# A change to a kernel

A Trainium2 kernel in raw Bass. Each change is traced through the code before it is run; then its result is given, and at the end why.

## The inputs

From the reference program:

~~~python
D_MODEL = 1024
BATCH = 1
SEQ = 256
DEPTH = 2
CHUNK = 64
Q_BLOCK = 128
LN_EPS = 1e-5
SB_HEADS = 8
SB_HEAD_DIM = 64
SB_WIDTH = SB_HEADS * SB_HEAD_DIM
RET_HEADS = 4
RET_HEAD_DIM = 128
RET_WIDTH = RET_HEADS * RET_HEAD_DIM
EVEN_IN = 3 * SB_WIDTH + 4 * RET_WIDTH
EVEN_MIX = SB_WIDTH + RET_WIDTH
DIFF_HEADS = 8
DIFF_HEAD_DIM = 64
DIFF_V_DIM = 2 * DIFF_HEAD_DIM
DIFF_QK = DIFF_HEADS * 2 * DIFF_HEAD_DIM
DIFF_VW = DIFF_HEADS * DIFF_V_DIM
ODD_IN = 2 * DIFF_QK + DIFF_VW
N_GROUPS = 4
EXPERTS_PER_GROUP = 8
N_EXPERTS = N_GROUPS * EXPERTS_PER_GROUP
TOP_K = 2
EXPERT_FF = 512
MOE_BLOCK = 128
N_EVEN = (DEPTH + 1) // 2
N_ODD = DEPTH // 2
GRID_W = 64
CTX_LEN = 256
N_MIXERS = 4
EPS = 1e-6
ROPE_THETA = 10000.0
NEG_INF = -1e30
HEAD_DIM = 64
D_FF = -(-(8 * D_MODEL) // (3 * 256)) * 256
SWA_HEADS = D_MODEL // HEAD_DIM
SWA_KV_HEADS = 4
SWA_WINDOW = 128
NA_HEADS = D_MODEL // HEAD_DIM
NA_KH = 8
NA_KW = 16
NA_QCB = 16
NA_SLAB = 2 * NA_KW
MLA_HEADS = 16
MLA_NOPE = 64
def setup_inputs(seed=0):
    out = dict(first_inputs(seed))
    for name, value in second_inputs(seed + 1).items():
        if name != "x":
            out[name + "_2"] = value
    return out
def setup_inputs(seed=0):
    import zlib
    import numpy as np
    out = dict(_drawn_inputs(seed))
    spreads = {}
    factors = {'b_ada': 2.813,
     'ret_gn_g': 8.0,
     'lambda_q1': 3.441,
     'lambda_k1': 5.108,
     'lambda_q2': 3.379,
     'lambda_k2': 4.735,
     'diff_subln_g': 8.0,
     'moe_b_group': 8.0,
     'moe_b_router': 5.877,
     'b_ada_2': 4.385,
     'g_mix_2': 8.0,
     'g_ffn_2': 2.67,
     'swa_g_q_2': 8.0,
     'swa_g_k_2': 8.0,
     'swa_sink_2': 8.0,
     'na_g_q_2': 8.0,
     'na_g_k_2': 8.0,
     'na_rpb_2': 8.0}
    for name, (base, spread) in spreads.items():
        noise = np.random.default_rng([zlib.crc32(name.encode()), seed]).standard_normal(out[name].shape)
        drawn = base * np.exp(spread * noise) if base else spread * noise
        out[name] = __import__('jax').numpy.asarray(drawn.astype(out[name].dtype))
    for name, factor in factors.items():
        out[name] = (out[name] * factor).astype(out[name].dtype)
    return out
~~~

## The kernel

This version passes the check below. Parts that the changes do not touch are left out, as marked.

~~~python
from contextlib import ExitStack
import numpy as np
import concourse.bass as bass
from concourse import mybir
F32 = mybir.dt.float32
I32 = mybir.dt.int32
ALU = mybir.AluOpType
ACT = mybir.ActivationFunctionType
AX_X = mybir.AxisListType.X
P = 128
D = 1024
KT = D // P
S = 256
# ... lines 14 to 26 left out
LAMBDA_INIT = 0.8 - 0.6 * float(np.exp(-0.3))
# ... lines 28 to 160 left out
def build(nc, a, out):
    ctx = ExitStack()
    with ctx:
        def sb(name, shape, dt=F32):
            return ctx.enter_context(nc.sbuf_tensor(name, shape, dt))
        def sem(name):
            return ctx.enter_context(nc.semaphore(name))
# ... lines 168 to 179 left out
        tiny = sb("tiny", [P, 96])
# ... lines 181 to 185 left out
        bank = [ctx.enter_context(nc.psum_tensor(f"bank{i}", [P, 512], F32)) for i in range(8)]
# ... lines 187 to 189 left out
        def C(name, i=0, n=None):
            lo, hi = COLS[name]
            return cols[:, lo + i:hi if n is None else lo + i + n]
        first = res[:, 1].rearrange("p k s -> p (k s)")
        decay = first[:, 0:1536].rearrange("p (h w) -> p h w", w=384)
        after = first[:, 1920:2048]
        ident, ones = K("ident"), K("ones")
        dist = K("sbmask")
        x = res[:, 0]
        o1 = u[:, 1]
        both = lambda t, k: t[:, :, k, :]
# ... lines 201 to 233 left out
        dsq = X(0, 8, S)
        dr = W(0, 8, S)
# ... lines 236 to 286 left out
        bank_of, nth, ahead = [], [], []
# ... lines 288 to 304 left out
        def job(name, tiles, sources=(), release=None):
            tile0[name] = state["t"]
            slot0[name] = len(loads)
            for _ in range(tiles):
                new_tile(state["x"][state["at"] % len(state["x"])])
                state["at"] += 1
            for i, src in enumerate(sources):
                by_tile = release is None or i == len(sources) - 1
                new_load(src, ("tile", state["t"] - 1) if by_tile else ("down", release + i + 1))
# ... lines 314 to 332 left out
        def context_sources(kind, i):
            def pair(name, g):
                return (name, g), a[name][g, 0].rearrange("p (k n) -> p k n", n=2 * P)
            if kind == "q":
                return pair("ctx_qkv", i // 2)
            if kind in ("k", "v"):
                return pair("ctx_qkv", 4 if kind == "k" else 5)
            if kind == "out":
                return pair("ctx_out", i // 2)
            if kind in ("gate", "up"):
                return pair("ctx_gate_up", (i + FFT * (kind == "up")) // 2)
# ... lines 344 to 348 left out
            if kind == "k3":
                return pair("ctx_kv3", i // 2)
            if kind == "v3":
                return pair("ctx_kv3", 4 + i // 2)
# ... lines 353 to 368 left out
                        ctx_tile("S", i)
# ... lines 370 to 372 left out
                        ctx_tile("T", i - 3)
# ... lines 374 to 461 left out
        for n in range(DIFF_HEADS + 3):
            if n < DIFF_HEADS:
                job(f"dS{n}", 2)
            if n % 2 and n < 8:
                ada_jobs(3, n // 2, n // 2 + 1)
            if 2 <= n < DIFF_HEADS + 2:
                job(f"dT{n - 2}", 1)
# ... lines 469 to 474 stand in the diff
        x_banks(X_BANKS)
        job("ln1a", 2)
        ctx_jobs("ln1a")
        job("route1", 1 + 4)
        ctx_jobs("route1a")
        job("route1c", 1)
# ... lines 481 to 546 left out
        moved = [sem(f"bank{i}_moved") for i in range(8)]
# ... lines 548 to 561 left out
        u_act, u_dve = sem("u_by_act"), sem("u_by_dve")
        x_act = sem("residual_by_act")
        xs_done = sem("residual_scaled")
        sq_act = sem("squares_by_act")
        cent_done = sem("centred_by_dve")
        sb_d, sb_e, sb_sp, sb_a, sb_w = (sem(f"sb_{n}") for n in ("negabs", "log", "softplus", "exponent", "weights"))
        ret_done = sem("retention_ready")
# ... lines 569 to 574 stand in the diff
        route_dve = sem("routing_ready")
        route_act = sem("routing_exponentials")
        info_done = sem("block_table_ready")
        moe = []
        for l in range(2):
            moe.append({n: sem(f"moe{l}_{n}") for n in (
                "selected", "gathered", "xg_by_act", "xg_by_dve", "phase", "silu", "hidden", "turned", "turned_out",
# ... lines 582 to 593 left out
        def is_filled(eng, t):
            eng.wait_ge(filled[bank_of[t]], nth[t])
        def is_moved(eng, t):
            eng.wait_ge(moved[bank_of[t]], nth[t])
        def T(name, i=0):
            return tile0[name] + i
        def B(t):
            return bank[bank_of[t]]
# ... lines 602 to 675 left out
        def _(pe):
            def open_tile(t):
                if ahead[t] is not None:
                    is_moved(pe, ahead[t])
                return B(t)
# ... lines 681 to 730 left out
            def one_tile(t, calls):
                b = open_tile(t)
                for args in calls(b):
                    r = mm(*args)
                r.then_inc(filled[bank_of[t]], 1)
            def ln_sums(name, n_sq):
# ... lines 737 to 741 left out
                for k in range(KT):
# ... lines 743 to 746 left out
                    r = mm(b[:, 0:S], ones, x[:, k], k == 0, k == KT - 1)
# ... lines 748 to 771 left out
            def context_tile(kind, i):
                w = context_weights(kind, i)
                at = P * (i % 2)
                one_tile(ctile[kind, i], lambda o: [
                    (o[:, 0:S], w[:, k, at:at + P], uc[:, k], k == 0, k == KT - 1) for k in range(KT)])
            def context_tokens(kind, i):
                w = context_weights(kind, i)
                at = P * (i % 2)
                one_tile(ctile[kind, i], lambda o: [
# ... lines 781 to 784 left out
            def ctx(*point):
                for kind, i in points[point]:
                    if kind == "rms":
                        o = open_tile(ctile[kind, i])
                        for k in range(KT):
                            pe.wait_ge(c_sq, KT * i + k + 1)
                            r = mm(o[:, 0:S], ones, csq(i, k), k == 0, k == KT - 1)
# ... lines 792 to 800 left out
                    elif kind == "nrm":
                        pe.wait_ge(c_nsq, i + 1)
                        one_tile(ctile[kind, i], lambda o: [(o[:, :], K("blk64"), cnsq(i))])
                    elif kind == "swap":
                        pe.wait_ge(c_nrm, 1)
                        one_tile(ctile[kind, i], lambda o: [(o[:, :], K("swap"), cpair(4))])
                    elif kind == "head":
# ... lines 808 to 812 left out
                        if i < HQ:
# ... lines 814 to 816 left out
                            one_tile(ctile["S", i], lambda o: [
                                (o[:, S * b:S * b + S], cq[at, i // 2, P * b:P * b + P], keys) for b in range(2)])
                        if i % 2 and i >= 5:
                            pair = (i - 5) // 2
                            is_moved(pe, ctile["T", 2 * pair])
                            is_moved(pe, ctile["T", 2 * pair + 1])
                            g = 64 * (pair // 2)
                            one_tile(ctile["O", pair], lambda o: [
# ... lines 825 to 829 left out
                            t = ctile["T", v]
# ... lines 831 to 836 left out
                    elif kind == "out":
                        if i == 0:
                            for pair in range(8):
                                is_moved(pe, ctile["O", pair])
# ... lines 841 to 845 left out
                    elif kind == "down":
# ... lines 847 to 852 left out
                        one_tile(ctile[kind, i], lambda o: [
# ... lines 854 to 859 left out
                    elif kind == "nrm3":
                        pe.wait_ge(c_nsq3, i + 1)
                        one_tile(ctile[kind, i], lambda o: [(o[:, :], K("blk64"), cnsq(i))])
                    elif kind == "v3":
                        context_tokens(kind, i)
            def spread(n):
                pe.wait_ge(spread_done, n + 1)
                for i in range(2):
                    one_tile(T(f"spread{n}", i), lambda o: [(o[:, :], ones, spread_in[n][:, 512 * i:512 * i + 512])])
            def square_sums(t, n_sq, width, squares):
                b = open_tile(t)
                for k in range(KT):
                    pe.wait_ge(sq_act, KT * (n_sq - 1) + k + 1)
                    r = mm(b[:, 0:width], ones, squares(k), k == 0, k == KT - 1)
                r.then_inc(filled[bank_of[t]], 1)
            def even():
# ... lines 876 to 880 left out
                def sb_scores(b):
                    for i in range(4):
# ... lines 883 to 885 left out
                        one_tile(T(f"sbS{b}", i), lambda o: [
                            (o[:, 0:256], sk[:, h // 2, 0:P], sq_pad[:, h]),
                            (o[:, 256:384], sk[:, h // 2, P:S], sq_pad[:, h, P:S])])
                def sb_sums(b):
                    pe.wait_ge(sb_sp, b + 1)
                    pe.wait_ge(first_in, 16)
                    for i in range(4):
                        one_tile(T(f"sbR{b}", i), lambda o: [
                            (o[:, 0:256], after, sb_l[:, i, 0:256], True, False),
                            (o[:, 128:256], ones, sb_l[:, i, 256:384], False, True),
                            (o[:, 256:384], after, sb_l[:, i, 256:384])])
                def sb_values(b):
# ... lines 898 to 900 left out
                    for i in range(2):
                        calls = []
                        t = T(f"sbO{b}", i)
                        o = B(t)
# ... lines 905 to 910 left out
                        one_tile(t, lambda o: calls)
# ... lines 912 to 930 left out
                for h in range(4):
                    one_tile(T("retS", h), lambda o: [
# ... lines 933 to 938 left out
                for h in range(4):
                    is_moved(pe, T("retS", h))
                    one_tile(T("retO", h), lambda o: [
# ... lines 942 to 944 left out
                for h in range(2):
                    is_moved(pe, T("retO", 2 * h + 1))
                    is_moved(pe, T("retO", 2 * h))
                    one_tile(T("retM", h), lambda o: [(o[:, :], ones, ret_o[:, 2 * h:2 * h + 2])])
                ada(2, 6, 8)
                pe.wait_ge(ret_done, 1)
                for h in range(2):
                    one_tile(T("retV", h), lambda o: [(o[:, :], ones, ret_s[:, 2 * h:2 * h + 2])])
# ... lines 953 to 955 left out
                pe.wait_ge(o_done, 1)
# ... lines 957 to 960 left out
                for g in range(2):
                    project(f"out0.{g}", lambda k: o1[:, k], S)
# ... lines 963 to 965 left out
            def odd():
# ... lines 967 to 975 left out
                one_tile(T("lam"), lambda o: [(o[:, 0:2], ones, tiny[:, 0:2])])
# ... lines 977 to 982 left out
                for n in range(DIFF_HEADS + 3):
                    if n < DIFF_HEADS:
                        for m in range(2):
                            q = dq_pad[:, 2 * n + m]
                            one_tile(T(f"dS{n}", m), lambda o: [
# ... lines 988 to 999 left out
                        r.then_inc(filled[bank_of[t]], 1)
                    if n >= 3:
                        h = n - 3
                        is_moved(pe, T(f"dT{h}"))
                        one_tile(T(f"dO{h}"), lambda o: [
                            (o[:, 0:256], dv[:, 0, P * h:P * h + P], daT[:, h % 2, 0:256], True, False),
# ... lines 1006 to 1016 stand in the diff
                    project(f"out1.{g}", normed, S)
                ada_sums(3, "a")
                ln_sums("ln1a", 3)
            def routing(l):
                m = moe[l]
                ctx(f"ln{l}a")
                rhs = modulated(1 + 2 * l)
                pe.wait_ge(wroute_in, 32 * (l + 1))
# ... lines 1025 to 1042 left out
                one_tile(t, lambda o: [
                    (o[:, 0:32], K("before"), ch[:, 0:32]),
                    (o[:, 32:64], K("before"), ch[:, 32:64], True, False),
                    (o[:, 32:64], ones, ch[:, 0:32], False, True),
                    (o[:, 64:96], ones, ch[:, 0:32], True, False),
                    (o[:, 64:96], ones, ch[:, 32:64], False, True)])
# ... lines 1049 to 1138 left out
            def head_sums(L, i):
                pe.wait_ge(nsq_done, NB[L] + i + 1)
                one_tile(NT(L, i), lambda o: [(o[:, 0:S], K("blk64"), nsq(i))])
            def rotate(i):
                pe.wait_ge(nrm_q, i + 1)
                src = wq[:, i] if i < 8 else kx[:, i - 8]
                one_tile(RT(i), lambda o: [(o[:, 0:S], K("rot"), src)])
            def attention(L):
                for n in range(HQ + 4):
                    if n < HQ:
# ... lines 1149 to 1151 left out
                        for far in range(2):
                            for d in range(2):
# ... lines 1154 to 1162 left out
                                r = mm(B(tiles[d])[:, S * far:S * far + S], q[:, P * qb:P * qb + P], keys)
# ... lines 1164 to 1175 left out
                    if n >= 5 and n % 2:
                        pair = (n - 5) // 2
                        for v in (2 * pair, 2 * pair + 1):
# ... lines 1179 to 1181 left out
                        t = T(f"aO{L}.{pair}")
                        o = B(t)
                        for kb in range(4):
                            for j in range(2):
                                v = 2 * pair + j
# ... lines 1187 to 1191 left out
                        one_tile(t, lambda o: calls)
                for pair in range(HQ // 2):
                    is_moved(pe, T(f"aO{L}.{pair}"))
            def ffn(L):
# ... lines 1196 to 1202 left out
                for i in range(FFT // 2):
                    w = slot(slot0[f"down{L}"] + i)
                    for k in range(2):
                        f = 2 * i + k
                        for c in range(8):
                            t = T(f"down{L}", c)
                            r = mm(B(t)[:, 0:S], w[:, k, P * c:P * c + P], hidden[:, f], f == 0, f == FFT - 1)
# ... lines 1210 to 1213 left out
            def second(L):
# ... lines 1215 to 1218 left out
                if L == 2:
                    for g in range(3):
                        w = panel_slots(f"in2.{g}")
                        for kind, i in panels2[g]:
                            if kind == "in":
                                c = P * (i % 4)
                                one_tile(tile2["in", i], lambda o: [
                                    (o[:, 0:S], w(k)[:, c:c + P], ru(k), k == 0, k == KT - 1) for k in range(KT)])
                            elif kind == "v":
                                one_tile(tile2["v", i], lambda o: [
# ... lines 1229 to 1235 left out
                    one_tile(T("kswap"), lambda o: [(o[:, :], K("swap"), kx.rearrange("p a s -> p (a s)"))])
# ... lines 1237 to 1240 left out
                else:
                    for g in range(2):
                        project(f"in3.{g}", ru, S)
                    for g in range(2, 6):
                        w = panel_slots(f"in3.{g}")
                        if g < 4:
                            for i in range(4):
                                one_tile(IT(g, i), lambda o: [
# ... lines 1249 to 1251 left out
                        else:
                            for i in range(2):
                                one_tile(IT(g, i), lambda o: [
# ... lines 1255 to 1283 left out
        def _(act):
# ... lines 1285 to 1287 left out
            def deviation(tile, o, width, n, eps):
                is_filled(act, tile)
                f(o, B(tile)[:, 0:width], ACT.Sqrt, scale=1.0 / n, bias=K(eps)).then_inc(moved[bank_of[tile]], 1)
            def layer_norm(name, which, L):
# ... lines 1292 to 1295 left out
                deviation(T(name, 1), lnrow, S, D, "eps_ln")
                for k in range(KT):
                    cnt["cent"] += 1
                    act.wait_ge(cent_done, cnt["cent"])
                    f(x[:, k], x[:, k], ACT.Identity, bias=C(f"ln{which}_b", KT * L + k, 1)).then_inc(x_act, 1)
# ... lines 1301 to 1312 left out
            def copy_tile(t, o, width, func=ACT.Copy, **kw):
                is_filled(act, t)
                f(o, B(t)[:, 0:width], func, **kw).then_inc(moved[bank_of[t]], 1)
            def ctx(*point):
                for kind, i in points[point]:
# ... lines 1318 to 1326 left out
                    elif kind == "rms":
                        L, half = divmod(4 + i, 2)
                        deviation(ctile[kind, i], crow, S, D, "eps_rms")
# ... lines 1330 to 1343 left out
                    elif kind == "nrm":
# ... lines 1345 to 1353 left out
                        deviation(ctile[kind, i], crn(i), 512, 64, "eps_rms")
                    elif kind == "swap":
                        copy_tile(ctile[kind, i], cks.rearrange("p a s -> p (a s)"), 512)
                    elif kind == "head":
                        if i < HQ:
                            act.wait_ge(c_z, i + 1)
                            sm = tiny[:, 16 + 16 * (i % 4):32 + 16 * (i % 4)]
                            t = ctile["S", i]
                            if i >= 4:
                                is_filled(act, ctile["T", i - 4])
                            elif i == 3:
                                is_filled(act, t)
                            for b in range(2):
                                r = f(cz[i % 4][:, S * b:S * b + S], B(t)[:, S * b:S * b + S], ACT.Exp,
                                      bias=sm[:, 4 + b:5 + b], accum_out=sm[:, 6 + b:7 + b])
                            r.then_inc(moved[bank_of[t]], 1)
                            f(sm[:, 8:10], sm[:, 4:6], ACT.Exp, bias=C("sink", i, 1)).then_inc(c_e, 1)
# ... lines 1371 to 1374 left out
                            copy_tile(ctile["T", v], cpT[:, v % 2].rearrange("p a s -> p (a s)"), 512)
# ... lines 1376 to 1388 left out
                    elif kind == "nrm3":
                        if i >= 2:
                            act.wait_ge(c_nrm3, i - 1)
                        deviation(ctile[kind, i], crn(i), 512, 64, "eps_rms")
# ... lines 1393 to 1398 left out
            def pad_heads(t, o0, o1_):
                is_filled(act, t)
                f(o0, B(t)[:, 0:S], ACT.Identity, scale=K("halfcol")[:, 0:1])
                f(o1_, B(t)[:, 0:S], ACT.Identity, scale=K("halfcol")[:, 1:2]).then_inc(moved[bank_of[t]], 1)
            def even():
# ... lines 1404 to 1408 left out
                for b in range(2):
# ... lines 1410 to 1421 left out
                    for i in range(2):
                        copy_tile(T(f"sbO{b}", i), o1[:, 2 * b + i], S)
                for i in range(4):
                    copy_tile(T("even.6", i), rg[:, i], S, ACT.Silu)
                for h in range(2):
                    deviation(T("retV", h), X(512 * h, 512), 512, P, "eps_ln")
                ctx("even")
                layer_norm("ln0a", 1, 0)
            def odd():
# ... lines 1431 to 1441 left out
                copy_tile(T("lam"), tiny[:, 2:4], 2, ACT.Exp)
                for n in range(DIFF_HEADS + 4):
                    if n < DIFF_HEADS:
                        act.wait_ge(soft_z, n + 1)
                        sm = tiny[:, 16 + 16 * (n % 2):32 + 16 * (n % 2)]
# ... lines 1447 to 1450 left out
                                r = f(z, z, ACT.Exp, bias=sm[:, 4 + c:5 + c], accum_out=sm[:, 8 + c:9 + c])
                        r.then_inc(soft_e, 1)
                    if 2 <= n < DIFF_HEADS + 2:
                        h = n - 2
                        if h >= 2:
                            is_filled(act, T(f"dO{h - 2}"))
                        copy_tile(T(f"dT{h}"), daT[:, h % 2], 384)
# ... lines 1458 to 1464 stand in the diff
                modulate(l, 1)
                ctx(f"ln{l}a")
                for i in range(2):
                    copy_tile(T(f"route{l}", 1 + i), xnat[:, 0, 512 * i:512 * i + 512], 512)
                ctx(f"route{l}a")
                act.wait_ge(route_dve, 2 * l + 1)
                f(route[:, R_EXP:R_EXP + 10], route[:, R_EXP:R_EXP + 10], ACT.Exp).then_inc(route_act, 1)
# ... lines 1472 to 1505 left out
            def rms(L, half, name):
# ... lines 1507 to 1515 left out
                deviation(T(name), X(0, S), S, D, "eps_rms")
# ... lines 1517 to 1521 left out
            def head_norms(L):
# ... lines 1523 to 1535 left out
                if L == 2:
                    for kind, i in steps2:
# ... lines 1538 to 1540 left out
                        elif kind == "nrm":
                            if i >= 2:
                                act.wait_ge(nrm_q, i - 1)
                            deviation(NT(2, i), X(2048 + 512 * (i % 2), S), S, 64, "eps_rms")
                    return
                square(0)
                for i in range(16):
# ... lines 1548 to 1554 left out
                    deviation(NT(L, i), X(2048 + 512 * (i % 2), S), S, 64, "eps_rms")
            def attention(L):
                def exps(q):
# ... lines 1558 to 1560 left out
                    sm = tiny[:, 16 + 16 * (q % 4):32 + 16 * (q % 4)]
                    z = zbuf[L][q % 6]
                    f(z[:, S:2 * S], B(tS)[:, S:2 * S], ACT.Exp, bias=sm[:, 4:5],
                      accum_out=sm[:, 6:7]).then_inc(moved[bank_of[tS]], 1)
                    if L == 2:
                        f(sm[:, 8:9], C("sink", h, 1), ACT.Exp, bias=sm[:, 4:5])
# ... lines 1567 to 1612 left out
        def _(dve):
# ... lines 1614 to 1618 left out
            tt, ts, stt = dve.tensor_tensor, dve.tensor_scalar, dve.scalar_tensor_tensor
            def ada(L, g0, g1):
                for g in range(g0, g1):
# ... lines 1622 to 1625 left out
                    dve.transpose(adaT[:, :], B(t)[:, :]).then_inc(moved[bank_of[t]], 1)
# ... lines 1627 to 1631 left out
            def ada_sums(L, part):
# ... lines 1633 to 1635 left out
                bias = C("b_ada", 48 * L + a0, a1 - a0).unsqueeze(2).broadcast_to([P, a1 - a0, 2])
                tt(mod[:, L, a0:a1], B(t)[:, 0:2 * (a1 - a0)].rearrange("p (a c) -> p a c", c=2), bias,
                   ALU.add).then_inc(moved[bank_of[t]], 1)
# ... lines 1639 to 1641 left out
            def spread(n, at):
                step(tt(spread_in[n].rearrange("p (k m) -> p k m", m=P), ident.unsqueeze(1).broadcast_to([P, KT, P]),
                        cond[:, at:at + KT].unsqueeze(2).broadcast_to([P, KT, P]), ALU.mult))
                dve.tensor_copy(tiny[:, 90:91], tiny[:, 91:92]).then_inc(spread_done, 1)
# ... lines 1646 to 1648 left out
            def dots(L, s0, s1):
                n = {0: 0, 1: 0 if s0 < 8 else 1, 3: 2}[L]
                for i in range(s0, s1):
                    r, count, _, _ = loads[dot_at[L, i]]
                    dve.wait_ge(loaded[r], 16 * count)
                    for c in range(2):
                        w = ring[:, r, D * c:D * c + D]
                        v = dve.tensor_tensor_reduce(out=w, in0=w, in1=spread_in[n], scale=1.0,
                                                     scalar=C("b_ada", 48 * L + 2 * i + c, 1), op0=ALU.mult, op1=ALU.add,
# ... lines 1658 to 1662 left out
            def scales(L, part):
                if L < 2 and part == "b":
                    ts(mod[:, L, 16:24, 0], mod[:, L, 16:24, 0], 1.0, None, ALU.add)
                at, name = (8, "g_mix") if part == "a" else (32, "g_ffn")
                if L < 2:
                    n = 8 if part == "a" else 16
                    r = ts(mod[:, L, at:at + n, 0], mod[:, L, at:at + n, 0], 1.0, None, ALU.add)
                else:
                    g = C(name, KT * (L - 2), KT).unsqueeze(2).broadcast_to([P, KT, 2])
                    w = 1 if (L, part) == (3, "b") else 2
                    r = stt(mod[:, L, at:at + 8, 0:w], mod[:, L, at:at + 8, 0:w], 1.0, g[:, :, 0:w], ALU.add, ALU.mult)
                r.then_inc(mod_done, 1)
                dve.wait_ge(mod_done, MOD_N[L, int(part == "b")])
            def modulate(L, half):
                for k in range(U_DVE):
                    if L or half:
                        dve.wait_ge(x_act, cnt["x"] - KT + k + 1)
                    ts(u[:, 0, k], x[:, k], mod[:, L, 24 * half + 8 + k, 0:1], mod[:, L, 24 * half + k, 0:1],
                       ALU.mult, ALU.add).then_inc(u_dve, 1)
            def copy_tile(t, o, width):
                is_filled(dve, t)
                dve.tensor_copy(o, B(t)[:, 0:width]).then_inc(moved[bank_of[t]], 1)
            def ctx(*point):
                for kind, i in points[point]:
                    if kind == "rms":
                        L, half = divmod(4 + i, 2)
                        invert(ctile[kind, i], crow)
                        for k in range(KT):
                            stt(uc[:, k], hc[:, k], mod[:, L, 24 * half + 8 + k, 1:2], crow, ALU.mult,
                                ALU.mult).then_inc(c_cent, 1)
                    elif kind == "nrm":
                        p = NORM_PAIRS[i]
                        invert(ctile[kind, i], crn(i))
                        g = tiny[:, 8:9] if p < 4 else C("swa_gk")
                        stt(cpair(p), cpair(p), g, crn(i), ALU.mult, ALU.mult).then_inc(c_nrm, 1)
                    elif kind == "head":
                        if i >= 6 and i % 2 == 0:
                            pair = (i - 6) // 2
                            copy_tile(ctile["O", pair], uc[:, pair], S)
                        if 2 <= i < HQ + 2:
                            v = i - 2
                            sm = tiny[:, 16 + 16 * (v % 4):32 + 16 * (v % 4)]
# ... lines 1705 to 1707 left out
                            step(dve.reciprocal(sm[:, 12:14], sm[:, 10:12]))
                            for b in range(2):
                                r = ts(z[:, S * b:S * b + S], z[:, S * b:S * b + S], sm[:, 12 + b:13 + b], None, ALU.mult)
                            r.then_inc(c_p, 1)
                        if i < HQ:
                            t = ctile["S", i]
                            sm = tiny[:, 16 + 16 * (i % 4):32 + 16 * (i % 4)]
                            is_filled(dve, t)
                            step(dve.tensor_reduce(sm[:, 0:2], B(t)[:, :].rearrange("p (b k) -> p b k", b=2), AX_X,
                                                   ALU.max))
                            ts(sm[:, 4:6], sm[:, 0:2], C("sink", i, 1), -1.0, ALU.max, ALU.mult).then_inc(c_z, 1)
                    elif kind == "out":
                        t = ctile[kind, i]
                        is_filled(dve, t)
                        stt(hc[:, i], B(t)[:, 0:S], mod[:, 2, 16 + i, 1:2], hc[:, i], ALU.mult,
                            ALU.add).then_inc(moved[bank_of[t]], 1)
                    elif kind == "up":
# ... lines 1725 to 1727 left out
                        tt(chid[:, i % 4], chid[:, i % 4], B(t)[:, 0:S], ALU.mult).then_inc(moved[bank_of[t]], 1)
                    elif kind == "down":
                        t = ctile[kind, i]
                        is_filled(dve, t)
                        for h in range(2):
# ... lines 1733 to 1735 left out
                            r = stt(hc[:, k], B(t)[:, S * h:S * h + S], mod[:, 2, 40 + k, 1:2], hc[:, k], ALU.mult, ALU.add)
                        r.then_inc(moved[bank_of[t]], 1)
                    elif kind == "nrm3":
                        invert(ctile[kind, i], crn(i))
                        v = nkc[:, 2 * i:2 * i + 2].rearrange("p a s -> p (a s)")
                        stt(v, v, C("na_gk"), crn(i), ALU.mult, ALU.mult).then_inc(c_nrm3, 1)
            def layer_norm(name, which, L):
# ... lines 1743 to 1746 left out
                for k in range(KT):
                    stt(x[:, k], B(t)[:, 0:S], -1.0 / D, x[:, k], ALU.mult, ALU.add).then_inc(cent_done, 1)
                cnt["cent"] += KT
                dve.wait_ge(cent_done, cnt["cent"])
                dve.tensor_copy(tiny[:, 90:91], tiny[:, 91:92]).then_inc(moved[bank_of[t]], 1)
                if name == "ln0a":
                    ada(1, 2, 4)
                invert(T(name, 1), lnrow)
                for k in range(KT):
                    stt(x[:, k], x[:, k], C(f"ln{which}_g", KT * L + k, 1), lnrow, ALU.mult,
# ... lines 1757 to 1759 left out
            def invert(t, v):
                is_moved(dve, t)
                step(dve.reciprocal(v, v))
            def add_mixer(L):
                cnt["xs"] += 1
                dve.wait_ge(xs_done, cnt["xs"])
                for g in range(2):
                    for i in range(4):
                        t, k = T(f"out{L}.{g}", i), 4 * g + i
                        is_filled(dve, t)
                        stt(x[:, k], B(t)[:, 0:S], mod[:, L, 16 + k, 0:1], x[:, k], ALU.mult,
                            ALU.add).then_inc(moved[bank_of[t]], 1)
                    if L == 0 and g == 0:
                        ada_sums(2, "b")
            def even():
                dve.memset(tiny[:, :], 0.0).then_inc(chain_v, 1)
# ... lines 1776 to 1791 left out
                step(ts(tiny[:, 8:9], C("swa_gq"), 0.125, None, ALU.mult))
                step(ts(tiny[:, 9:10], C("na_gq"), 0.125, None, ALU.mult))
# ... lines 1794 to 1796 left out
                def sb_distances(b):
                    if b:
                        is_filled(dve, T("sbO0", 1))
                    for i in range(4):
                        t = T(f"sbS{b}", i)
                        is_filled(dve, t)
                        tt(sb_z[:, i], B(t)[:, 0:384], K("sbmask"), ALU.add).then_inc(moved[bank_of[t]], 1)
                    for i in range(4):
                        is_moved(dve, T(f"sbS{b}", i))
                    step(ts(sb_t, sb_z, 0.0, None, ALU.max))
                    stt(sb_l, sb_t, -2.0, sb_z, ALU.mult, ALU.add).then_inc(sb_d, 1)
# ... lines 1808 to 1810 left out
                def sb_exponents(b):
                    for i in range(4):
                        t = T(f"sbR{b}", i)
                        is_filled(dve, t)
                        tt(sb_z[:, i], sb_z[:, i], B(t)[:, 0:384], ALU.subtract).then_inc(moved[bank_of[t]], 1)
                    for i in range(4):
                        is_moved(dve, T(f"sbR{b}", i))
                    dve.tensor_copy(tiny[:, 90:91], tiny[:, 91:92]).then_inc(sb_a, 1)
# ... lines 1819 to 1845 left out
                for h in range(4):
                    t = T("retS", h)
                    is_filled(dve, t)
                    tt(ret_p[:, h], B(t)[:, 0:384], decay[:, h], ALU.mult).then_inc(moved[bank_of[t]], 1)
# ... lines 1850 to 1854 left out
                for h in range(2):
# ... lines 1856 to 1858 left out
                    stt(v, B(t)[:, :].rearrange("p (a s) -> p a s", a=2), -1.0 / P, v, ALU.mult,
                        ALU.add).then_inc(moved[bank_of[t]], 1)
# ... lines 1861 to 1864 left out
                for h in range(2):
                    invert(T("retV", h), X(512 * h, 512))
                step(tt(ret_o, ret_o, X(0, 4, S), ALU.mult))
                for h in range(4):
                    is_moved(dve, T("even.6", h))
                    r = stt(o1[:, 4 + h], ret_o[:, h], C("ret_g", h, 1), rg[:, h], ALU.mult, ALU.mult)
                r.then_inc(o_done, 1)
                ada(2, 8, 10)
                ctx("even")
                ada(2, 10, 12)
                add_mixer(0)
                layer_norm("ln0a", 1, 0)
            def odd():
# ... lines 1878 to 1884 stand in the diff
                for g in (2, 3):
                    for i in range(4):
                        copy_tile(T(f"odd.{g}", i), dk[:, 4 * (g - 2) + i], S)
                    dots(1, 14 + 5 * (g - 2), 19 + 5 * (g - 2))
                dots_ready(1, "b")
                for i in range(2):
# ... lines 1891 to 1893 left out
                step(tt(tiny[:, 4:5], tiny[:, 3:4], tiny[:, 2:3], ALU.subtract))
                step(ts(tiny[:, 5:6], tiny[:, 4:5], -LAMBDA_INIT, None, ALU.add))
                for n in range(DIFF_HEADS + 2):
                    if n < DIFF_HEADS:
                        sm = tiny[:, 16 + 16 * (n % 2):32 + 16 * (n % 2)]
                        for m in range(2):
                            t = T(f"dS{n}", m)
                            is_filled(dve, t)
                            stt(dz3[n % 3][:, m], dist, -(2.0 ** -(n + 1)), B(t)[:, 0:384], ALU.mult,
                                ALU.add).then_inc(moved[bank_of[t]], 1)
# ... lines 1904 to 1908 left out
                        ts(sm[:, 4:8], sm[:, 0:4], -1.0, None, ALU.mult).then_inc(soft_z, 1)
                    if 1 <= n <= DIFF_HEADS:
                        h = n - 1
                        sm = tiny[:, 16 + 16 * (h % 2):32 + 16 * (h % 2)]
                        dve.wait_ge(soft_e, n)
                        step(dve.reciprocal(sm[:, 12:16], sm[:, 8:12]))
                        step(ts(sm[:, 14:16], sm[:, 14:16], tiny[:, 5:6], None, ALU.mult))
                        for qb, (lo, hi) in enumerate(((0, 128), (128, 384))):
                            r = ts(dz3[h % 3][:, 1, lo:hi], dz3[h % 3][:, 1, lo:hi], sm[:, 14 + qb:15 + qb], None, ALU.mult)
# ... lines 1918 to 1920 left out
                        for qb, (lo, hi) in enumerate(((0, 128), (128, 384))):
                            r = stt(da[:, h % 2, lo:hi], dz3[h % 3][:, 0, lo:hi], sm[:, 12 + qb:13 + qb],
                                    dz3[h % 3][:, 1, lo:hi], ALU.mult, ALU.add)
                        r.then_inc(soft_p, 1)
                    if n % 2 and n < 8:
                        ada(3, n // 2, n // 2 + 1)
                for i in range(4):
                    pair = o1[:, 2 * i:2 * i + 2]
# ... lines 1929 to 1938 stand in the diff
            def routing(l):
                ctx(f"ln{l}a")
                if l == 0:
                    ada_sums(1, "a")
                at = {"n": R_SMALL}
                def new(*dims):
                    n = int(np.prod(dims))
# ... lines 1946 to 1954 left out
                def first_of(v, top, n, out_index, eq):
                    step(tt(eq, v, wide(top, n), ALU.is_equal))
                    step(stt(eq, eq, -1000.0, iota_of(n), ALU.mult, ALU.add))
                    step(dve.tensor_reduce(out_index, eq, AX_X, ALU.min))
                    step(ts(out_index, out_index, 1000.0, None, ALU.add))
# ... lines 1960 to 1964 left out
                logits = B(t)[:, 0:72].rearrange("p (a b) -> p a b", a=2)
                bias = C("b_route", 36 * l, 36).unsqueeze(1).broadcast_to([P, 2, 36])
                tt(lg, logits, bias, ALU.add).then_inc(moved[bank_of[t]], 1)
# ... lines 1968 to 1987 left out
                step(stt(rest, eq8, NEG, ing, ALU.mult, ALU.add))
# ... lines 1989 to 1992 left out
                for c in range(2):
                    r = stt(eid[:, c], grp, float(PER_GROUP), idx[:, c], ALU.mult, ALU.add)
# ... lines 1995 to 2007 left out
                dve.tensor_copy(rank, B(t)[:, 0:96]).then_inc(moved[bank_of[t]], 1)
# ... lines 2009 to 2011 left out
                step(stt(key, cnt_, 32.0, K("rev")[:, 32 * l:32 * l + 32], ALU.mult, ALU.add))
# ... lines 2013 to 2032 left out
                step(stt(home, rk, float(BLK), home, ALU.mult, ALU.add))
# ... lines 2034 to 2041 left out
                step(stt(base, base, float(BLK), cap, ALU.mult, ALU.subtract))
# ... lines 2043 to 2056 left out
                step(ts(den[:, 1], ex[:, :, 4], 1.0, None, ALU.add))
                step(tt(den[:, 0], den[:, 0], den[:, 1], ALU.mult))
                step(dve.reciprocal(gate[:, 0], den[:, 0]))
                step(tt(gate[:, 1], gate[:, 0], ex[:, :, 4], ALU.mult))
                bc = route[:, R_BC:R_BC + 1024].rearrange("p (a b) -> p a b", b=P)
                for c in range(2):
                    for tb in range(2):
                        ts(bc[:, 2 * c + tb], ones, dest[:, c, tb:tb + 1], None, ALU.mult)
                        r = ts(bc[:, 4 + 2 * c + tb], ones, gate[:, c, tb:tb + 1], None, ALU.mult)
# ... lines 2066 to 2073 left out
                step(ts(fl[0:1, more], fl[0:1, more], float(N_EXPERTS - 1), 1.0, ALU.min, ALU.add))
# ... lines 2075 to 2080 left out
            def experts(l):
# ... lines 2082 to 2084 left out
                def select():
                    for tb in range(2):
                        r = ts(sel[:, tb], K("iota"), dest[:, 0, tb:tb + 1], None, ALU.is_equal)
                    r.then_inc(m["step"], 1)
                def select2():
                    for tb in range(2):
                        r = stt(sel[:, tb], K("iota"), dest[:, 1, tb:tb + 1], sel[:, tb], ALU.is_equal, ALU.add)
# ... lines 2092 to 2098 left out
                def one_pass(i, ctx):
                    stt(selT, drow[:, 0], slotcol, drow[:, 2], ALU.is_equal, ALU.mult)
                    stt(selT2, drow[:, 1], slotcol, drow[:, 3], ALU.is_equal, ALU.mult).then_inc(m["step"], 1)
# ... lines 2102 to 2104 left out
                    for k in range(4, 8):
                        ts(xg[:, k], bank[1][:, P * (k - 4):P * (k - 4) + P], mod[:, l, 32 + k, 0:1],
                           mod[:, l, 24 + k, 0:1], ALU.mult, ALU.add).then_inc(m["xg_by_dve"], 1)
                    ts(slotcol, slotcol, float(P), None, ALU.add)
                    ts(dest, dest, -float(P), None, ALU.add).then_inc(m["step"], 1)
# ... lines 2110 to 2136 left out
                for k in range(KT):
                    stt(x[:, k], acc[:, k], mod[:, l, 40 + k, 0:1], x[:, k], ALU.mult, ALU.add).then_inc(res_ready, 1)
# ... lines 2139 to 2141 left out
            def rms(L, half, name):
# ... lines 2143 to 2150 left out
                invert(T(name), X(0, S))
                for k in range(KT):
                    stt(u[:, 0, k], x[:, k], mod[:, L, 24 * half + 8 + k, 0:1], X(0, S), ALU.mult,
                        ALU.mult).then_inc(cent_done, 1)
                cnt["cent"] += KT
            def add_second(L, names, gate):
                for k, t in enumerate(names):
                    is_filled(dve, t)
                    stt(x[:, k], B(t)[:, 0:S], mod[:, L, gate + k, 0:1], x[:, k], ALU.mult,
                        ALU.add).then_inc(moved[bank_of[t]], 1)
            def head_norms(L):
                def rotate(i):
# ... lines 2163 to 2166 left out
                    tt(w, B(t)[:, 0:S], rope[:, 256:512], ALU.mult).then_inc(moved[bank_of[t]], 1)
                    step(tt(v, v, rope[:, 0:256], ALU.mult))
                    tt(v, v, w, ALU.add).then_inc(nrm_done, 1)
                if L == 2:
                    dve.wait_ge(rope_in, 16)
                    for kind, i in steps2:
                        if kind == "nrm":
                            r = X(2048 + 512 * (i % 2), S)
                            invert(NT(2, i), r)
                            v = wq[:, i] if i < 8 else kx[:, i - 8]
                            g = tiny[:, 8:9] if i < 8 else C("swa_gk")
                            stt(v, v, g, r, ALU.mult, ALU.mult).then_inc(nrm_q, 1)
# ... lines 2179 to 2183 left out
                for i in range(16):
# ... lines 2185 to 2190 left out
                    invert(NT(L, i), r)
                    v, g = (nq[:, i], tiny[:, 9:10]) if i < 8 else (nk[:, i - 8], C("na_gk"))
                    stt(v, v, g, r, ALU.mult, ALU.mult).then_inc(nrm_q, 1)
            def attention(L):
                def scalars(n):
                    return tiny[:, 16 + 32 * (n % 2):48 + 32 * (n % 2)].rearrange("p (d c) -> p d c", d=2)
                def shift(n):
                    h, qb = 2 * (n // 2), n % 2
                    sm = scalars(n)
                    for d in range(2):
# ... lines 2201 to 2204 left out
                        r = dve.tensor_reduce(sm[:, d, 0:1], B(t)[:, S:2 * S], AX_X, ALU.max)
                    step(r)
                    if L == 2:
                        step(tt(sm[:, :, 0], sm[:, :, 0], C("sink", h, 2), ALU.max))
# ... lines 2209 to 2213 left out
                    for d in range(2):
# ... lines 2215 to 2219 left out
                        r = dve.tensor_tensor_reduce(
                            out=zbuf[L][(2 * n + d) % 6][:, 0:S], in0=B(T(f"aS{L}.{n}", d))[:, 0:S], in1=bias, scale=1.0,
                            scalar=sm[:, d, 0:1], op0=ALU.add, op1=ALU.max, accum_out=sm[:, d, 1:2])
                    step(r)
                    ts(sm[:, :, 4], sm[:, :, 1], -1.0, None, ALU.mult).then_inc(soft_z, 2)
                def norm(n):
# ... lines 2226 to 2228 left out
                    step(dve.reciprocal(sm[:, :, 11], sm[:, :, 10]))
                    for d in range(2):
                        z = zbuf[L][(2 * n + d) % 6]
                        ts(z, z, sm[:, d, 11:12], None, ALU.mult).then_inc(soft_p, 1)
                for n in range(HQ + 5):
# ... lines 2234 to 2237 left out
                    if n >= 6 and n % 2 == 0:
                        pair = (n - 6) // 2
                        copy_tile(T(f"aO{L}.{pair}"), u[:, 0, pair], S)
            def second(L):
# ... lines 2242 to 2248 left out
                for n in range(FFT):
# ... lines 2250 to 2252 left out
                    tt(hidden[:, n], hidden[:, n], B(t)[:, 0:S], ALU.mult).then_inc(moved[bank_of[t]], 1)
# ... lines 2254 to 2306 left out
        per = SLOT // n
# ... lines 2308 to 2358 left out
~~~

## The check

Each version is built for the chip and then run in the instruction-level simulator with its race detector on. The run must end, and the outputs must be finite and agree with the reference within bounds. A version can fail by a data race, a semaphore race, a deadlock, NaN or inf, wrong values, a read of memory that it has not written, or a refusal by the build. The simulator fills memory that was never written with NaN and refuses most reads of bytes that still belong to an earlier tile.

## Change 1, to the kernel above

~~~diff
--- before.py
+++ after.py
@@ -469,6 +469,7 @@
             if n >= 3:
                 job(f"dO{n - 3}", 1)
         job("dV", 4)
+        job("dB", 4)
         for g in range(2):
             job(f"out1.{g}", 4, panel(a["odd_w_out"][0], g))
         job("adafin3a", 1)
@@ -569,6 +570,7 @@
         soft_z, soft_e, soft_p = sem("scores_shifted"), sem("exponentials_ready"), sem("probabilities_ready")
         lam_p = sem("lambda_products")
         o_done = sem("attention_output_ready")
+        dr_done = sem("head_deviations_inverted")
         nrm_q = sem("head_normed")
         nrm_done = sem("head_rotated")
         bias_in = [sem(f"bias{i}_loaded") for i in range(4)]
@@ -1006,11 +1008,20 @@
                             (o[:, 128:256], dv[:, 1, P * h:P * h + P], daT[:, h % 2, 256:384], False, True)])
                 for i in range(4):
                     pe.wait_ge(ret_done, 2 + i)
-                    one_tile(T("dV", i), lambda o: [(o[:, :], ones, dsq[:, 2 * i:2 * i + 2])])
+                    one_tile(T("dV", i), lambda o: [
+                        (o[64 * j:64 * j + 64, 0:S], ones[:, 0:64], dsq[:, 2 * i + j]) for j in range(2)])
                 waited = set()
+                def broadcast(i):
+                    pe.wait_ge(dr_done, i + 1)
+                    one_tile(T("dB", i), lambda o: [
+                        (o[:, S * j:S * j + S], ones[64 * j:64 * j + 64, :], dr[64 * j:64 * j + 64, i]) for j in range(2)])
                 def normed(k):
                     if k // 2 not in waited:
-                        pe.wait_ge(o_done, 2 + k // 2)
+                        if k == 0:
+                            broadcast(0)
+                        if k // 2 < 3:
+                            broadcast(k // 2 + 1)
+                        is_moved(pe, T("dB", k // 2))
                         waited.add(k // 2)
                     return o1[:, k]
                 for g in range(2):
@@ -1458,7 +1469,7 @@
                     if n >= 4:
                         copy_tile(T(f"dO{n - 4}"), o1[:, n - 4], S)
                 for i in range(4):
-                    deviation(T("dV", i), dr[:, 2 * i:2 * i + 2], 512, P, "eps_ln")
+                    deviation(T("dV", i), dr[:, i], S, P, "eps_ln")
                 layer_norm("ln1a", 1, 1)
             def experts(l):
                 m = moe[l]
@@ -1878,7 +1889,7 @@
                 modulate(1, 0)
                 ctx("ln0b")
                 tt(tiny[:, 0:2], C("lam", 0, 2), C("lam", 2, 2), ALU.mult).then_inc(lam_p, 1)
-                ts(tiny[:, 6:7], C("subln"), 1.0 - LAMBDA_INIT, None, ALU.mult)
+                ts(tiny[:, 6:7], C("subln"), (1.0 - LAMBDA_INIT) / 64, None, ALU.mult)
                 spread(1, 0)
                 spread_ready(1)
                 dots(1, 8, 14)
@@ -1929,10 +1940,15 @@
                     is_moved(dve, T(f"dO{2 * i}"))
                     is_moved(dve, T(f"dO{2 * i + 1}"))
                     tt(dsq[:, 2 * i:2 * i + 2], pair, pair, ALU.mult).then_inc(ret_done, 1)
-                for i in range(4):
-                    pair = o1[:, 2 * i:2 * i + 2]
-                    invert(T("dV", i), dr[:, 2 * i:2 * i + 2])
-                    stt(pair, pair, tiny[:, 6:7], dr[:, 2 * i:2 * i + 2], ALU.mult, ALU.mult).then_inc(o_done, 1)
+                for i in range(5):
+                    if i < 4:
+                        is_moved(dve, T("dV", i))
+                        dve.reciprocal(dr[:, i], dr[:, i]).then_inc(dr_done, 1)
+                    if i:
+                        t, pair = T("dB", i - 1), o1[:, 2 * i - 2:2 * i]
+                        is_filled(dve, t)
+                        stt(pair, pair, tiny[:, 6:7], B(t)[:, :].rearrange("p (a s) -> p a s", a=2), ALU.mult,
+                            ALU.mult).then_inc(moved[bank_of[t]], 1)
                 add_mixer(1)
                 ada_sums(3, "a")
                 layer_norm("ln1a", 1, 1)
~~~

### Trace

1. The hunks in order.
- Hunk 1: `job("dB", 4)` adds four PSUM tiles after the four `dV` tiles.
- Hunk 2: new semaphore `dr_done`.
- Hunk 3 (PE): each `dV` tile becomes two matmuls into `o[64j:64j+64, 0:256]`. A new `broadcast(i)` writes `dB` tile i with two matmuls of K = 64. `normed` loses the `o_done` wait and gains `is_moved(pe, dB)`.
- Hunk 4 (ACT): `deviation` writes `dr[:, i]`, width 256.
- Hunk 5 (DVE): `tiny[:, 6:7]` is divided by 64.
- Hunk 6 (DVE): a five-trip loop with the reciprocal on `dr[:, i]`, then an `stt` that reads the `dB` bank.

2. Values. `dV` tile i, j = 0: `ones[:, 0:64]` (K = 128, M = 64) times `dsq[:, 2i]` puts the column sums of head 2i on partitions 0 to 63. With j = 1, head 2i+1 goes on partitions 64 to 127. ACT reads `B(tile)[:, 0:256]` on all 128 partitions, and all are written. `dr[:, i]` then holds sqrt(sum/128 + eps), and its reciprocal r after DVE. `broadcast` sums 64 equal rows: columns 0:256 get 64·r of head 2i, columns 256:512 get 64·r of head 2i+1, on all 128 partitions. The factor 1/64 in `tiny[:, 6:7]` cancels this. The view `p (a s) -> p a s` with a = 2 matches `o1[:, 2i-2:2i]` for tile i−1. `tiny[:, 6:7]` has no other printed reader. The arithmetic equals the old one.

3. Operand legality. The `dV` outputs start at PSUM partitions 0 and 64, both legal column tile positions. In `broadcast`, `ones[64j:…]` and `dr[64j:…]` start at the same partition, 0 or 64, so the row position agrees for both operands. The `stt` has one PSUM tensor input, one SBUF tensor input and an SBUF pointer scalar, all from partition 0, which VectorE allows. `dr[:, 0..3]` is written by ACT before each read; `dr[:, 4..7]` is no longer read.

4. The two `dV` matmuls share a bank. Do they conflict? They are column tiles: partitions 0–63 (quadrants 0, 1) and 64–127 (quadrants 2, 3). The Trainium skill, "PSUM — Partial Sum Buffer", states that different column tiles may use one bank at once on disjoint partitions, and that a first matmul clears bits only in the quadrants it writes. The single `then_inc` on the last matmul covers both, since the Trainium skill, "TensorE: Matmul & The Clock Gate", states that matmuls end in program order. Nothing conflicts here.

5. The chain on `dr`. ACT writes `dr[:, i]` with `then_inc(moved[dV i])`. DVE waits `is_moved(dve, T("dV", i))`, inverts in place and increments `dr_done`: 1 at i = 0, 3 at i = 2, 4 at i = 3. PE waits `dr_done >= i + 1` in `broadcast(i)`. One engine increments the semaphore in a strict FIFO, so each value names one reciprocal. The removed `step` is replaced by this wait, since DVE no longer reads `dr` after the reciprocal.

6. `normed` by hand, first panel.
- k = 0: `broadcast(0)`, `broadcast(1)`, wait moved(dB0).
- k = 2: `broadcast(2)`, wait moved(dB1).
- k = 4: `broadcast(3)`, wait moved(dB2).
- k = 6: `k // 2 < 3` is false, wait moved(dB3).

DVE order: rec0; rec1, stt(dB0); rec2, stt(dB1); rec3, stt(dB2); stt(dB3). `broadcast(1)` needs rec1, which precedes stt(dB0). `broadcast(2)` needs rec2, which follows stt(dB0), whose fill is already issued. `broadcast(3)` needs rec3, after stt(dB1), filled at k = 0. No cycle forms among these waits. Each `moved` increment sits on the `stt` that writes the pair of `o1`, so PE's read of `o1[:, k]` is ordered after the write.

7. The removed `o_done` increments. Four increments and the waits for 2 to 5 go together. The printed wait `pe.wait_ge(o_done, 1)` is met by the increment in `even()`. The `stt` overwrites `pair`, which the earlier `tt` read; that `tt` reaches it through `ret_done`, the `dV` fill, ACT, `dr_done` and the `dB` fill. Any later use of `o_done` would lie in lines left out.

8. Bank rotation. The `dB` tiles are planned before the `out1.0` tiles but written from inside `project("out1.0")`. `open_tile` waits for `ahead[t]` to be moved. If `project` opened an `out1.0` tile on the bank of a `dB` tile before that `broadcast` was issued, PE would wait on itself. With eight banks in rotation, `dV` takes four, `dB` the other four, and `out1.0` lands on the `dV` banks, which ACT moves without any `dB`. `out1.1` lands on the `dB` banks, all moved by k = 6. The body of `project` and the bank list in force are left out, so this cannot be settled from the printed lines.

9. The two matmuls of `broadcast(i)`. Both go through one `one_tile` call, so `o` is the single bank `B(T("dB", i))`:
`(o[:, S * j:S * j + S], ones[64 * j:64 * j + 64, :], dr[64 * j:64 * j + 64, i])`.
- j = 0: operands on partitions 0–63, row tile 0; output partitions 0–127, bytes 0 to 1023 of the bank.
- j = 1: operands on partitions 64–127, row tile 64; output partitions 0–127, bytes 1024 to 2047 of the same bank.

Both write all four quadrants of one bank from different row tiles. Is anything between them? `one_tile` runs `for args in calls(b): r = mm(*args)` with no wait in the loop, and only the last matmul carries an increment. `pe.wait_ge(dr_done, i + 1)` and the `open_tile` wait both stand before the first matmul. Program order does not separate them in time: matmuls on distinct row groups run concurrently, starting a few nanoseconds apart, as the TensorE page cited in step 4 states. The Trainium skill, "PSUM — Partial Sum Buffer", states that different row tiles cannot access one bank at the same time, that software must synchronise them, and that such a pair raised the collision error at four or more fp32 columns. Here each writes 256 columns. Disjoint columns do not help, since the collision goes by bank and quadrant. The body of `mm` is left out; the printed calls pass it nothing that orders the pair. This is an unordered same-bank pair on every trip, first at `broadcast(0)`.

10. Weighing. Values, operand rules, `dr_done` counts and the `o1` hand-over close on printed lines. The row-tile pair of step 9 is present on every schedule and is met at k = 0 of `out1.0`. The bank-rotation hang of step 8 is only possible and rests on lines left out, so it ranks below. The forecast is a PSUM bank conflict between the two matmuls of `broadcast(0)`, reported as a data race.

Verdict before the run: it fails with a data race (chance of passing: 25 in 100).

### Result

The version failed with a data race.

~~~text
PsumBankConflict: PSUM bank conflict (core 0): PE WRITE(bank7) and the earlier PE WRITE(bank7) both use PSUM bank 7, partitions 0-31, and nothing orders them: the earlier instruction is PE instruction #2405 and engine PE is only synchronized with PE instructions through #2398. PSUM collision: two Tensor Engine matmuls from different row tiles (stationary operands at SBUF partitions 0 and 64, tiling mode 64x128) write the same PSUM bank quadrant (partitions 0-127 and 0-127) without ordering. The PE array runs different row tiles of one tiling mode concurrently; on trn2 this is NRT error 1004 (PSUM_COLLISION) at 4 or more fp32 columns per matmul and silently wrong sums at 1-2 columns.
Prior Instruction I-5908 :  PE Matmult wait:S[bank7_moved]>=50 out=[dt.float32@bank7_set:[[512, 128], [1, 256]]] in=[dt.float32@work_set:[[12288, 64], [1, 256]], dt.float32@const_set+128:[[1710, 64], [1, 128]]] start_tensor_calc=True stop_tensor_calc=True tile_size=(64, 128) tile_position=(0, 0) 
Current Instruction I-5909 :  PE Matmult out=[dt.float32@bank7_set+256:[[512, 128], [1, 256]]] in=[dt.float32@work_set+786432:[[12288, 64], [1, 256]], dt.float32@const_set+109568:[[1710, 64], [1, 128]]] start_tensor_calc=True stop_tensor_calc=True tile_size=(64, 128) tile_position=(64, 0)  update:S[bank7_filled]++1
~~~

## Trying a fix

Step 9 found this: I-5908 at tile_position (0, 0) and I-5909 at (64, 0) are the j = 0 and j = 1 matmuls of `broadcast(0)`, both in bank7. The repair can put a completion wait between them; `o_done`, idle after `even()` on the printed lines, can count it.

~~~diff
--- before.py
+++ after.py
@@ -1014,6 +1014,9 @@
                 def broadcast(i):
                     pe.wait_ge(dr_done, i + 1)
-                    one_tile(T("dB", i), lambda o: [
-                        (o[:, S * j:S * j + S], ones[64 * j:64 * j + 64, :], dr[64 * j:64 * j + 64, i]) for j in range(2)])
+                    t = T("dB", i)
+                    b = open_tile(t)
+                    mm(b[:, 0:S], ones[0:64, :], dr[0:64, i]).then_inc(o_done, 1)
+                    pe.wait_ge(o_done, 2 + i)
+                    mm(b[:, S:2 * S], ones[64:P, :], dr[64:P, i]).then_inc(filled[bank_of[t]], 1)
                 def normed(k):
                     if k // 2 not in waited:
~~~

The lower-row matmul now increments `o_done` on completion, and PE waits for 2 to 5 before the upper-row one, so each same-bank pair is ordered. The wait depends only on a matmul already issued. `even()` supplies the first count and no other printed line uses it later. The second start flag clears bits, not the first half's data. The remaining risks are a left-out use of `o_done` and the bank rotation of step 8; both look small. Chance of passing: 87 in 100.

The patched version passed the check.

The pass confirms that a completion wait between the two matmuls cures the fault, though the patched version was not run on a chip. All four `dB` tiles still hold two heads each. It gives up the overlap of the two row tiles in each `broadcast`, and lets PE add to `o_done`, which DVE incremented before. That no left-out line needs `o_done` otherwise was a guess, and the run met no conflict with it.

## Why change 1 failed

The rule is the one that step 9 takes from its PSUM page: different row tiles must not write one bank and quadrant at the same time, and software has to order them. Before the change each `dV` matmul took `ones` and `dsq` over all 128 partitions, so no two row tiles met in these sums; the pair came in with `broadcast`. A chip would be harmed too: that page reports error 1004 at four or more fp32 columns (not run on a chip).

The trace in hindsight. The forecast was right, and step 9 decided it. Step 8 rested on left-out lines: "With eight banks in rotation" was assumed, since `project` and the bank list are not printed. The first run stopped at the conflict. The patched version keeps the four `dB` tiles and the `broadcast` calls inside `normed`, and it ends, so the hang does not occur in this order. The message settles step 9's doubt about `mm`: I-5909 has no wait. It also gives the trip: the `work_set` operands sit at offsets 0 and 786432 = 64 * 12288, and `dr[:, i]` would add 256 * i, so i is 0 and this is `broadcast(0)`.

To carry over. When matmuls take their operands from different partition ranges (K below 128, different row tiles of one tiling mode), check that their outputs do not share a PSUM bank and quadrant without a wait for the earlier one's completion; disjoint columns do not separate them.
